# A change to a kernel

A Trainium2 kernel in raw Bass. Each change is traced through the code before it is run; then its result is given, and at the end why.

## The inputs

From the reference program:

~~~python
D_MODEL = 2048
BATCH = 1
SEQ = 512
DEPTH = 2
N_A_LAYERS = DEPTH // 2
N_B_LAYERS = DEPTH - N_A_LAYERS
S5_WIDTH = D_MODEL
S5_GROUP = 16
S5_GROUPS = S5_WIDTH // S5_GROUP
S5_STATE = 64
DT_MIN = 1e-3
DT_MAX = 1e-1
FOX_HEAD_DIM = 128
FOX_HEADS = D_MODEL // FOX_HEAD_DIM
FOX_WIDTH = FOX_HEADS * FOX_HEAD_DIM
Q_BLOCK = 128
RMS_EPS = 1e-6
NEG_INF = -1e30
F32 = jnp.float32
DEPTH_2 = 1
HEAD_DIM = 64
ATT_WIDTH = 1024
RWKV_WIDTH = 1024
MIX_WIDTH = ATT_WIDTH + RWKV_WIDTH
N_ATT_HEADS = ATT_WIDTH // HEAD_DIM
N_RWKV_HEADS = RWKV_WIDTH // HEAD_DIM
DIL_PATTERNS = ((128, 1), (512, 4), (2048, 16))
ATT_BLOCK = 128
ROPE_THETA = 10000.0
DECAY_LORA = 64
AAA_LORA = 64
GATE_LORA = 160
NORM_EPS = 1e-5
LNX_EPS = 64e-5
SHIFT_WIDTH = 3 * RWKV_WIDTH + DECAY_LORA + AAA_LORA + GATE_LORA
IN_WIDTH = 4 * ATT_WIDTH + SHIFT_WIDTH + RWKV_WIDTH
_first_inputs = second_inputs
_narrow_inputs = second_inputs
_drawn_inputs = setup_inputs
def setup_inputs(seed=0):
    out = dict(first_inputs(seed))
    for name, value in second_inputs(seed + 1).items():
        if name != "x":
            out[name + "_2"] = value
    return out
def setup_inputs(seed=0):
    import zlib
    import numpy as np
    out = dict(_drawn_inputs(seed))
    spreads = {}
    factors = {'s5_a_re': 8.0, 's5_b_glu': 5.726}
    for name, (base, spread) in spreads.items():
        noise = np.random.default_rng([zlib.crc32(name.encode()), seed]).standard_normal(out[name].shape)
        drawn = base * np.exp(spread * noise) if base else spread * noise
        out[name] = __import__('jax').numpy.asarray(drawn.astype(out[name].dtype))
    for name, factor in factors.items():
        out[name] = (out[name] * factor).astype(out[name].dtype)
    return out
~~~

## The kernel

This version passes the check below. Parts that the changes do not touch are left out, as marked.

~~~python
import math
from contextlib import ExitStack
import numpy as np
import concourse.bass as bass
from concourse import mybir
F32 = mybir.dt.float32
F32R = mybir.dt.float32r
I32 = mybir.dt.int32
ALU = mybir.AluOpType
ACT = mybir.ActivationFunctionType
AX = mybir.AxisListType
P = 128
T = 512
D = 2048
KT = D // P
SG, SC, SP_ = 128, 16, 64
L = 8
# ... lines 18 to 24 left out
N_GATE = 64
N_FOX = 65
N_FO = 129
N_LORA = 145
N_RWKV = 148
# ... lines 30 to 36 left out
        self.eng, self.sem, self.n, self.i, self.per = eng, sem, 0, None, 0
# ... lines 38 to 47 left out
def bc(ap, axis, shape):
    return ap.unsqueeze(axis).to_broadcast(shape)
def program(nc, a):
    ctx = ExitStack()
    with ctx:
# ... lines 53 to 56 left out
        rhi = sb("rhi", [P, KT, T], F32R)
        rlo = sb("rlo", [P, KT, T], F32R)
        wraw = sb("wraw", [P, 2, D])
        whi = sb("whi", [P, 2, D], F32R)
        wlo = sb("wlo", [P, 2, D], F32R)
        g1 = sb("g1", [P, KT * T])
        g2 = sb("g2", [P, KT * T])
        vec = sb("vec", [P, NVEC])
        ident = sb("ident", [P, P])
        ones = sb("ones", [P, P])
        rstd = sb("rstd", [P, T])
        ssum = sb("ssum", [P, T])
        WKN = 9920
        wk = sb("wk", [P, WKN])
        bank = ctx.enter_context(nc.psum_tensor("bank", [P, 8, 512], F32))
        banks = [bank[:, i, :] for i in range(8)]
        acc = banks[0:2]
        w_in = [sem("w_in0"), sem("w_in1")]
        w_hi = sem("w_hi")
        w_lo = sem("w_lo")
        w_sc = sem("w_sc")
        gemm = sem("gemm")
        evac = sem("evac")
        r_lo = sem("r_lo")
        r_hi = sem("r_hi")
        sq_f = sem("sq_f")
        ssq = sem("ssq")
        st_mm = sem("st_mm")
        st_sd = sem("st_sd")
        st_rd = sem("st_rd")
# ... lines 87 to 98 left out
        def pieces(n):
            ks = k_range(n)
# ... lines 101 to 103 left out
        def columns(n):
            ks = k_range(n)
            return slice(ks[0] * P, (ks[-1] + 1) * P)
        def w_load(sp, n, slot, last=False):
# ... lines 108 to 110 left out
            sp.dma_start(wraw[:, slot, c], of[:, c]).then_inc(w_in[slot], 16)
        def w_load_next(sp, n, slot, last=False):
            sp.wait_ge(w_lo, n - 1)
            w_load(sp, n, slot, last)
        def make_hi(act, n, slot, half, scaled=None):
            if scaled is not None:
                act.wait_ge(w_sc, scaled)
            act.wait_ge(w_in[slot], 16 * half + (80, -48)[slot])
            c = columns(n)
            act.activation(whi[:, slot, c], wraw[:, slot, c], ACT.Copy).then_inc(w_hi, 1)
        def make_lo(pool, n, slot, part=slice(None)):
            pool.wait_ge(w_hi, n + 1)
            for c in pieces(n)[part]:
# ... lines 124 to 144 stand in the diff
        scr_z = nc.dram_tensor("scr_z", [KT, P, T], F32).ap()
        scr_e = nc.dram_tensor("scr_e", [L, SG, 2 * SP_], F32).ap()
        scr_u = nc.dram_tensor("scr_u", [KT, L, P, NCH], F32).ap()
        scr_y = nc.dram_tensor("scr_y", [KT, L, P, NCH], F32).ap()
        def cut(base, plan):
# ... lines 150 to 176 left out
        ps_k, ps_st = banks[6], banks[7]
# ... lines 178 to 212 left out
        x_part = [sem(f"x_part{i}") for i in range(4)]
# ... lines 214 to 221 left out
        def col(base, k):
            if isinstance(k, int):
                return base[:, k * T:(k + 1) * T]
            return base[:, bass.ts(k, T)]
# ... lines 226 to 394 left out
        def quarters(phase):
            for i in range(GT // 2):
                for q in range(2):
                    for r in range(2):
                        half = r ^ phase
# ... lines 400 to 532 left out
        def steps(eng, step, link=None, per=0):
# ... lines 534 to 564 left out
        def power(d, link, outr, outi, inr, ini, mr, mi, t_, sign=ALU.subtract):
# ... lines 566 to 574 left out
        def state_powers(pool, link, ns):
            tmp = m["ta"][:, 0:256]
            for n in ns:
                mr, mi = (s_mr, s_mi) if n == 1 else s_sq[n // 4]
                to, of = slice(L - 2 * n, L - n), slice(L - n, L)
# ... lines 580 to 585 left out
        def parameters(d, link):
# ... lines 587 to 621 left out
            for i, n in ((0, 1), (1, 1), (2, 2), (4, 4)):
# ... lines 623 to 625 left out
                to = slice(i + 1, i + 1 + n)
# ... lines 627 to 648 left out
        def split_hi(act, src, gain, base, square=None, after=None, landed=None, ks=range(KT), at=None):
            for k in ks:
                i = k if at is None else at(k)
                col = src[:, i * T:(i + 1) * T]
# ... lines 653 to 656 left out
                if gain is None:
                    act.activation(rhi[:, k, :], col, ACT.Copy).then_inc(r_hi, 1)
                else:
                    act.activation(rhi[:, k, :], col, ACT.Copy, scale=vec[:, gain + k:gain + k + 1]).then_inc(r_hi, 1)
                if square is not None:
                    sqb, sbase = square
                    wait(act, ssq, sbase + k - 1)
                    act.activation(sqb[k % 2], col, ACT.Square).then_inc(sq_f, 1)
        def split_lo(d, src, gain, base, square=None, ks=range(KT), at=None):
            for k in ks:
                i = k if at is None else at(k)
                col = src[:, i * T:(i + 1) * T]
                d.wait_ge(r_hi, base + k + 1)
                if gain is None:
                    d.tensor_tensor(rlo[:, k, :], col, rhi[:, k, :].bitcast(F32), ALU.subtract).then_inc(r_lo, 1)
                else:
                    d.scalar_tensor_tensor(rlo[:, k, :], col, vec[:, gain + k:gain + k + 1],
# ... lines 674 to 681 stand in the diff
            else:
                d.tensor_tensor(ssum[:, :], ssum[:, :], sqb[k % 2], ALU.add).then_inc(ssq, 1)
# ... lines 684 to 689 stand in the diff
               .then_inc(st_sd, 1)
        def norm_recip(d, link, which, out=None):
            d.wait_ge(st_sd, which + 1)
            d.reciprocal(rstd[:, :] if out is None else out, rstd[:, :]).then_inc(st_rd, 1)
            d.wait_ge(st_rd, which + 1)
        glu_m = sem("glu_m")
        sg_f = [m["t1"], m["t2"]]
        sqb = [m["hs"], m["yg"]]
        h_sc = sem("h_sc")
        h_up = sem("h_up")
        o_sq = sem("o_sq")
# ... lines 701 to 703 left out
        def tile_pairs(eng, n0, n1, body, link=None, per=0):
# ... lines 705 to 716 left out
        def act_hi(act, n, u, h, scaled=None):
# ... lines 718 to 737 left out
        def dve_glu(d, link, n, u, h, j, y):
            d.wait_ge(evac, n + 3)
            link(d.tensor_tensor(sg_f[u], sg_f[u], col(g1, y), ALU.mult))
            d.tensor_tensor(col(g2, j), col(g2, j), sg_f[u], ALU.mult).then_inc(glu_m, 1)
        def act_out(act, n, u, h, j, gain, sbase, permuted, scaled=None):
            act_hi(act, n, u, h, scaled)
            act.wait_ge(gemm, n + 1)
            src, dst, sq = acc[u][:, :], col(g2, j), sqb[u]
            if permuted:
                src = src.rearrange("p (s k) -> p s k", s=L)
                dst = dst.rearrange("p (k s) -> p s k", s=L)
                sq = sq.rearrange("p (k s) -> p s k", s=L)
            wait(act, ssq, sbase + j - 1)
            act.activation(sq, src, ACT.Square).then_inc(o_sq, 1)
            act.activation(dst, src, ACT.Copy, scale=vcol(gain, j)).then_inc(evac, 1)
        def dve_square(d, j, u, sbase, first=False):
            d.wait_ge(o_sq, j + (sbase - 16) // 2 + 1)
            wait(d, ssq, sbase + j)
            if first:
                d.tensor_copy(ssum[:, :], sqb[u]).then_inc(ssq, 1)
            else:
                d.tensor_tensor(ssum[:, :], ssum[:, :], sqb[u], ALU.add).then_inc(ssq, 1)
# ... lines 760 to 772 stand in the diff
                d.wait_ge(h_sc, hbase + k + 1)
# ... lines 774 to 807 stand in the diff
                      ("pt", 1280), ("ccol", 64), ("mx", 4), ("nm", 4), ("sum", 4), ("ri", 4)])
        ones16 = mf["pt"][0:SC, 0:T]
        gz = mf["s"][0:SC, 0:T]
        gl = mf["s"][0:SC, T:2 * T]
        cum = ssum[0:SC, :]
        scr_c = nc.dram_tensor("scr_c", [SC, T], F32).ap()
# ... lines 814 to 818 left out
        fg_t = sem("fg_t")
        fg_cc = sem("fg_cc")
        fc_wr = sem("fc_wr")
        f_nb = sem("f_nb")
# ... lines 823 to 836 left out
        def scale_w(pool, n, slot, half, gain):
            pool.wait_ge(w_in[slot], 16 * half + (80, -48)[slot])
            raw = wraw[:, slot, :].rearrange("p (k c) -> p k c", k=KT)
            for q in range(QUARTERS):
                k = slice(q * KT // QUARTERS, (q + 1) * KT // QUARTERS)
# ... lines 842 to 850 stand in the diff
            link(d.memset(ones16, 1.0))
# ... lines 852 to 857 stand in the diff
            act.wait_ge(fg_z, 1)
            act.activation(gl, gl, ACT.Exp, scale=-1.0).then_inc(fg_e, 1)
            act.wait_ge(fg_e, 1)
            act.activation(gl, gl, ACT.Ln, bias=vec[0:SC, V_ONE:V_ONE + 1]).then_inc(fg_e, 1)
        def gate_pe(pe):
            pe.wait_ge(fg_c, 1)
            for b in range(4):
                ins = pe.transpose(ps_st[:, b * SC:(b + 1) * SC], cum[:, b * P:(b + 1) * P], ident[0:SC, 0:SC])
            ins.then_inc(fg_t, 1)
        def softmax_max(d, link, h):
            d.wait_ge(f_s, h + 1)
            d.wait_ge(f_nb, 16 * h + 16)
            wait(d, f_pt, h)
            for b in range(4):
                bank, at = s_at[b]
                n = (b + 1) * P
                c = mf["ccol"][:, b * SC + h:b * SC + h + 1] if isinstance(h, int) else \
                    mf["ccol"][:, bass.ds(h + b * SC, 1)]
                ins = d.scalar_tensor_tensor(mf["s"][:, tri[b]:tri[b] + n], banks[bank][:, at:at + n], c,
                                             mf["nb"][:, 0:n], ALU.add, ALU.subtract)
            link(ins)
            for b in range(4):
                dg = mf["s"][:, tri[b] + b * P:tri[b] + (b + 1) * P]
                ins = d.tensor_tensor(dg, dg, mask, ALU.add)
            link(ins)
            for b in range(4):
                ins = d.tensor_reduce(mf["mx"][:, b:b + 1], mf["s"][:, tri[b]:tri[b] + (b + 1) * P], AX.X, ALU.max)
            link(ins)
            d.tensor_scalar(mf["nm"], mf["mx"], -1.0, None, ALU.mult).then_inc(f_mx, 1)
        def softmax_divide(d, link, h):
            d.wait_ge(f_e, h + 1)
            link(d.reciprocal(mf["ri"], mf["sum"]))
            for b in range(4):
# ... lines 891 to 913 stand in the diff
            d.tensor_tensor(col(g2, h), banks[6][:, :], mf["zs"], ALU.mult).then_inc(f_g, 1)
        def fox_exp(act, h):
            act.wait_ge(f_mx, h + 1)
            for b in range(4):
                sc = mf["s"][:, tri[b]:tri[b] + (b + 1) * P]
                ins = act.activation(sc, sc, ACT.Exp, bias=mf["nm"][:, b:b + 1], accum_out=mf["sum"][:, b:b + 1])
            ins.then_inc(f_e, 1)
        def fox_silu(act, h):
            act.wait_ge(evac, 4 * h + (N_FOX + 6))
            wait(act, f_g, h)
            act.activation(mf["zs"], mf["zf"], ACT.Silu).then_inc(f_zs, 1)
        def fox_pt(act, h):
            act.wait_ge(f_pt, h + 1)
            wait(act, f_o, h)
            for b in range(4):
                bank, at = p_at[b]
# ... lines 930 to 967 stand in the diff
                    else:
# ... lines 969 to 992 stand in the diff
                w_ = (b + 1) * P
                ins = pe.matmul(banks[bank][:, at:at + w_], mf["qh"][:, b * P:(b + 1) * P], mf["kh"][:, 0:w_],
                                start=True, stop=True)
            ins.then_inc(f_s, 1)
        def fox_transpose(pe, h):
            pe.wait_ge(f_p, h + 1)
            for kb in range(4):
                bank, at = p_at[kb]
                for qb in range(kb, 4):
                    ins = pe.transpose(banks[bank][:, at + (qb - kb) * P:at + (qb - kb + 1) * P],
                                       mf["s"][:, tri[qb] + kb * P:tri[qb] + (kb + 1) * P], ident[:, :])
            ins.then_inc(f_pt, 1)
        def fox_values(pe, h):
            pe.wait_ge(f_pc, h + 1)
            pe.wait_ge(f_vc, h + 1)
            wait(pe, f_g, h)
            for kb in range(4):
                ins = pe.matmul(banks[6][:, kb * P:T], mf["vt"][:, kb * P:(kb + 1) * P],
                                mf["pt"][:, p_tri[kb]:p_tri[kb] + (4 - kb) * P], start=(kb == 0), stop=(kb == 3))
            ins.then_inc(f_o, 1)
# ... lines 1013 to 1038 left out
        lo_u = sem("lo_u")
        lo_a = sem("lo_a")
        rw_in = sem("rw_in")
# ... lines 1042 to 1073 left out
        rw_mu = sem("rw_mu")
        rw_cn = sem("rw_cn")
        rw_cs = sem("rw_cs")
# ... lines 1077 to 1087 stand in the diff
        scr_a = nc.dram_tensor("scr_a", [8, 5, P, T], F32).ap()
        scr_az = nc.dram_tensor("scr_az", [9, P, T], F32).ap()
        a_wr = sem("a_wr")
        a_zs = sem("a_zs")
        xt = cut(wk[:, 6560:], [("rcos", T), ("rsin", T), ("zt2", T), ("zt3", T), ("bias", 1280), ("st", 32)])
        def aside(d, p, i):
            d.wait_ge(gemm, 8 * p + (N_MIX + i + 1))
# ... lines 1095 to 1103 left out
            ins.then_inc(evac, 1)
        def aside_store(sp, p, i):
            sp.wait_ge(evac, 8 * p + (N_MIX + i + 3))
# ... lines 1107 to 1119 left out
        def xb_store(sp, j):
            sp.wait_ge(evac, N_B + j + 3)
            sp.dma_start(scr_x[:, j * T:(j + 1) * T], xb_at(j)).then_inc(xb_out, 16)
        def xb_add(d, j):
            d.wait_ge(gemm, N_B + j + 1)
            d.wait_ge(xb_in[j % 2], 16 * (j // 2) + 16)
            d.tensor_tensor(xb_at(j), xb_at(j), acc[j % 2][:, :], ALU.add).then_inc(evac, 1)
        def rw_inputs(d, link, p, i):
# ... lines 1128 to 1134 stand in the diff
            wait(d, rw_out, p)
            d.tensor_tensor(w["zs"], acc[1][:, :], rstd[:, :], ALU.mult).then_inc(evac, 1)
        def rw_silu(act, p):
            act.wait_ge(evac, 8 * p + (N_RWKV + 6))
# ... lines 1139 to 1142 left out
        def rw_dve(d, link, p, nxt):
# ... lines 1144 to 1170 left out
            d.tensor_tensor(w["kh"], w["k"], w["lw"], ALU.mult).then_inc(rw_op, 1)
# ... lines 1172 to 1174 left out
            def half(x):
# ... lines 1176 to 1428 left out
            def hi(i):
                if nxt or i < 4:
                    act.wait_ge(gemm, n1 + i)
                    make_hi(act, n1 + i + 1, (i + 1) % 2, 4 * p + (N_MIX + 1 + i) // 2)
# ... lines 1433 to 1578 left out
        def at_scores(pe, h):
# ... lines 1580 to 1585 left out
            for b in (3, 2, 1, 0):
# ... lines 1587 to 1590 left out
                to = ab_[hd][bank][:, o:o + n]
# ... lines 1592 to 1604 left out
        def at_exp(act, h, bs):
            hd = h % 2
            for b in bs:
                sc = at[f"s{hd}"][:, tri[b]:tri[b] + (b + 1) * P]
                act.wait_ge(a_mx, 4 * h + 4 - b)
                act.activation(sc, sc, ACT.Exp, scale=-1.0,
                               bias=stat(hd, 0, b, b + 1), accum_out=stat(hd, 1, b, b + 1)).then_inc(a_e, 1)
# ... lines 1612 to 1778 left out
        def dve_last(d, link, n, u, j, sbase, first=False):
# ... lines 1780 to 1796 left out
        def _(sp):
# ... lines 1798 to 1858 left out
            for k in range(KT):
                sp.wait_ge(f_r, k + 1)
                sp.dma_start(a["out"][:, k * T:(k + 1) * T], g1[:, k * T:(k + 1) * T]).then_inc(f_out, 16)
            sp.wait_ge(f_out, 16 * KT)
        @block.gpsimd
        def _(pool):
            pool.memset(ones[:, :], 1.0).then_inc(t_zero, 1)
# ... lines 1866 to 1878 left out
            steps(pool, pool_step)
            tile_pairs(pool, 32, 62, pool_lo)
# ... lines 1881 to 1895 stand in the diff
                rw_pool(pool, p, True)
            rw_pool(pool, 7, False)
            at_pool(pool)
            make_lo(pool, N_W2 + 2, 0)
            make_lo(pool, N_W2 + 3, 1)
            tile_pairs(pool, N_W2 + 4, N_W2 + 16, lambda p, n, u, h, j: make_lo(p, n, u))
        @block.scalar
        def _(act):
# ... lines 1904 to 1913 left out
            act.activation(pre["v8"], p_abs, ACT.Sin, bias=vec[:, V_HPI:V_HPI + 1], scale=-1.0).then_inc(pa_sc, 1)
# ... lines 1915 to 1920 left out
            for k in range(KT):
                if k < KT - 1:
                    act.wait_ge(x_rel, k + 1)
                else:
                    act.wait_ge(gemm, N_GLU)
# ... lines 1926 to 1934 left out
            act.wait_ge(gemm, N_WO)
            split_hi(act, g2, None, 0, after=(glu_m, 0), ks=range(0, 4))
# ... lines 1937 to 1957 stand in the diff
            split_hi(act, g2, None, 0, after=(f_g, 0), ks=range(6, 10))
            fox_pt(act, KT - 1)
            fox_silu(act, KT - 1)
# ... lines 1961 to 1976 stand in the diff
                elif i == 1:
# ... lines 1978 to 1984 stand in the diff
            with act.Fori(0, 7) as p:
                rw_act(act, p, True)
# ... lines 1987 to 1989 left out
            for j in (1, 2, 3):
                act_last(act, N_W2 + j, j % 2, (N_W2 + j) // 2, j)
# ... lines 1992 to 1998 stand in the diff
            d.sem_inc(evac, 2)
            d.sem_inc(a_wr, 16)
            d.wait_ge(cst, 48)
            step_size(d, link)
            split_lo(d, g1, V_G1, 0, (sqb0, 0))
# ... lines 2004 to 2012 left out
            d.wait_ge(gemm, N_GLU)
            d.tensor_tensor(zt, acc[1][:, :], rstd[:, :], ALU.mult).then_inc(evac, 1)
# ... lines 2015 to 2018 left out
            dve_glu(d, link, 46, 0, 23, 14, 10)
            split_lo(d, g2, None, 32, ks=range(0, 4))
# ... lines 2021 to 2037 stand in the diff
            softmax_divide(d, link, KT - 1)
            split_lo(d, g2, None, 64, ks=range(6, 10))
# ... lines 2040 to 2051 stand in the diff
            for i in range(3):
                rw_inputs(d, link, 0, i)
            rw_z(d, 0)
# ... lines 2055 to 2075 left out
        def _(pe):
            pe.wait_ge(cst, 48)
            pe.wait_ge(t_zero, 1)
            project(pe, 0, 0, wait_r=0)
            norm_sum(pe, 0)
            for n in range(1, EARLY):
                project(pe, n, n % 2)
# ... lines 2083 to 2094 stand in the diff
            fox_values(pe, KT - 1)
            project(pe, N_FO, 1, range(10, KT), wait_r=64)
            project(pe, N_FO + 1, 0)
# ... lines 2098 to 2106 stand in the diff
            rw_pe(pe, 7, False)
            at_pe(pe)
            for n in range(N_W2 + 1, N_W2 + 4):
                project(pe, n, n % 2)
            with pe.Fori(0, 6) as i:
                for u in range(2):
                    project(pe, 2 * i + (N_W2 + 4 + u), u)
# ... lines 2114 to 2119 stand in the diff
     [0, 16, 1, 1, 1, 1, 1, 1, 1, 1, 16, 16, 16, 16, 16, 16, 16, 27, 8, 8, 8, 8, 8, 8, 8, 1]).tolist()
def channel_order():
    return np.arange(D).reshape(KT, GT, SC).transpose(0, 2, 1).reshape(D)
# ... lines 2123 to 2131 left out
def lay_out(i):
    po, to = channel_order(), token_order()
# ... lines 2134 to 2155 left out
    vec = np.zeros((P, NVEC), np.float32)
# ... lines 2157 to 2167 left out
    mu = np.asarray(i["shift_mu_2"])[0]
# ... lines 2169 to 2208 left out
def tables():
# ... lines 2210 to 2219 left out
    bias = np.where(count > 0, np.log(np.maximum(count, 1)), -1e30)
    out["abias"] = np.concatenate([-bias[b * P:(b + 1) * P, 0:(b + 1) * P] for b in range(4)], axis=1)
    half = HEAD // 2
# ... lines 2223 to 2229 left out
HEAD = 64
# ... lines 2231 to 2242 left out
~~~

## The check

Each version is built for the chip and then run in the instruction-level simulator with its race detector on. The run must end, and the outputs must be finite and agree with the reference within bounds. A version can fail by a data race, a semaphore race, a deadlock, NaN or inf, wrong values, a read of memory that it has not written, or a refusal by the build. The simulator fills memory that was never written with NaN and refuses most reads of bytes that still belong to an earlier tile. The race detector takes semaphore waits and drains, with what follows from them, as order. Queue order serves between TensorE's matmuls and transposes, except in the row-tile case below; on another engine it does not order a compute instruction's write after an earlier compute instruction's read, whatever the distance. It also counts as data races, when nothing orders them, two engines on one PSUM bank and 32-partition quadrant, reads included; two matmuls from different row tiles of one tiling mode into one bank and quadrant; and two Pool instructions in which different Q7 cores both read or both write the same 16 partitions, the cores being counted from each operand's start partition. A wait on an engine's compute instruction covers its earlier compute instructions. Most reads of SBUF or PSUM bytes last written under another tensor's name are refused, padding included.

## Change 1, to the kernel above

~~~diff
--- before.py
+++ after.py
@@ -124,21 +124,22 @@
                 ins = pool.tensor_tensor(wlo[:, slot, c], wraw[:, slot, c], whi[:, slot, c].bitcast(F32), ALU.subtract)
             if part.stop is None:
                 ins.then_inc(w_lo, 1)
-        def project(pe, n, slot, ks=None, wait_r=None, done=True):
+        def project(pe, n, slot, ks=None, wait_r=None, done=True, to=None, held=None):
             first, last = k_range(n)[0], k_range(n)[-1]
+            out = acc[slot] if to is None else to
             if ks is None:
                 ks = k_range(n)
             if ks[0] == first:
                 pe.wait_ge(w_lo, n + 1)
-                pe.wait_ge(evac, n + 1)
+                pe.wait_ge(evac, n + 1 if held is None else held)
             for k in ks:
                 if wait_r is not None:
                     pe.wait_ge(r_lo, wait_r + k + 1)
                 whk = whi[:, slot, k * P:(k + 1) * P]
                 wlk = wlo[:, slot, k * P:(k + 1) * P]
-                pe.matmul(acc[slot][:, :], whk, rhi[:, k, :], start=(k == first), stop=False)
-                pe.matmul(acc[slot][:, :], whk, rlo[:, k, :], start=False, stop=False)
-                ins = pe.matmul(acc[slot][:, :], wlk, rhi[:, k, :], start=False, stop=(k == last))
+                pe.matmul(out[:, :], whk, rhi[:, k, :], start=(k == first), stop=False)
+                pe.matmul(out[:, :], whk, rlo[:, k, :], start=False, stop=False)
+                ins = pe.matmul(out[:, :], wlk, rhi[:, k, :], start=False, stop=(k == last))
             if ks[-1] == last and done:
                 ins.then_inc(gemm, 1)
             return ins
@@ -674,8 +675,8 @@
                                            rhi[:, k, :].bitcast(F32), ALU.mult, ALU.subtract).then_inc(r_lo, 1)
                 if square is not None:
                     add_square(d, *square, k)
-        def add_square(d, sqb, sbase, k):
-            d.wait_ge(sq_f, sbase + k + 1)
+        def add_square(d, sqb, sbase, k, fbase=None):
+            d.wait_ge(sq_f, (sbase if fbase is None else fbase) + k + 1)
             wait(d, ssq, sbase + k)
             if isinstance(k, int) and k == 0:
                 d.tensor_copy(ssum[:, :], sqb[0]).then_inc(ssq, 1)
@@ -684,6 +685,30 @@
         def norm_sum(pe, which):
             pe.wait_ge(ssq, 16 * which + 16)
             pe.matmul(ps_st[:, :], ones[:, :], ssum[:, :], start=True, stop=True).then_inc(st_mm, 1)
+        def norm_sum_last(pe, which, sq, squares):
+            pe.wait_ge(ssq, 16 * which + 15)
+            for b in range(4):
+                pe.matmul(ps_st[:, b:b + 1], ssum[:, b * P:(b + 1) * P], ones[:, 0:1], start=(b == 0), stop=False)
+            pe.wait_ge(o_sq, squares)
+            for b in range(4):
+                ins = pe.matmul(ps_st[:, b:b + 1], sq[:, b * P:(b + 1) * P], ones[:, 0:1], start=False, stop=(b == 3))
+                if b == 2:
+                    ins.then_inc(ssq, 1)
+            ins.then_inc(st_mm, 1)
+        def norm_root_by_token(act, eps, value):
+            act.wait_ge(st_mm, value)
+            act.activation(rstd[:, 0:4], ps_st[:, 0:4], ACT.Sqrt, bias=vec[:, eps:eps + 1], scale=1.0 / D)\
+               .then_inc(st_sd, 1)
+        def norm_diagonal(d, link, which):
+            d.wait_ge(st_sd, which + 1)
+            link(d.reciprocal(rstd[:, 0:4], rstd[:, 0:4]))
+            d.tensor_tensor(ssum.rearrange("p (b t) -> p b t", b=4), bc(ident[:, :], 1, [P, 4, P]),
+                            bc(rstd[:, 0:4], 2, [P, 4, P]), ALU.mult).then_inc(st_rd, 1)
+        def norm_spread(pe, which):
+            pe.wait_ge(st_rd, which + 1)
+            pe.matmul(banks[6], ones[:, :], ssum[:, :], start=True, stop=True).then_inc(st_mm, 1)
+        def root_table(act):
+            act.activation(rstd[:, 8:9], vec[:, V_ONE:V_ONE + 1], ACT.Sqrt)
         def norm_root(act, eps, ready, value):
             act.wait_ge(ready, value)
             act.activation(rstd[:, :], ps_st[:, :], ACT.Sqrt, bias=vec[:, eps:eps + 1], scale=1.0 / D)\
@@ -760,13 +785,21 @@
         def dve_out_squares(d, n0, sbase):
             dve_square(d, 0, n0 % 2, sbase, first=True)
             dve_square(d, 1, (n0 + 1) % 2, sbase)
-            with d.Fori(0, 7) as i:
+            with d.Fori(0, 6) as i:
                 for u in range(2):
                     dve_square(d, 2 * i + (2 + u), (n0 + u) % 2, sbase)
-        def residual_and_split(d, n, hbase, rgain, rbase):
+            dve_square(d, 14, n0 % 2, sbase)
+        def low_part(eng, k, rgain):
+            c = col(g1, k)
+            if rgain is None:
+                return eng.tensor_tensor(rlo[:, k, :], c, rhi[:, k, :].bitcast(F32), ALU.subtract)
+            return eng.scalar_tensor_tensor(rlo[:, k, :], c, vec[:, rgain + k:rgain + k + 1],
+                                            rhi[:, k, :].bitcast(F32), ALU.mult, ALU.subtract)
+        def residual_and_split(d, n, hbase, rgain, rbase, spread):
             def scaled(k):
                 d.tensor_tensor(banks[2 + k % 2], col(g2, k), banks[6], ALU.mult).then_inc(h_sc, 1)
             d.wait_ge(evac, n + 2)
+            d.wait_ge(st_mm, spread)
             scaled(0)
             for k in range(KT):
                 c = col(g1, k)
@@ -774,34 +807,89 @@
                 d.tensor_tensor(c, c, banks[2 + k % 2], ALU.add).then_inc(h_up, 1)
                 if k < KT - 1:
                     scaled(k + 1)
-                if rgain is None and k >= K_DVE:
-                    continue
-                d.wait_ge(r_hi, rbase + k + 1)
-                if rgain is None:
-                    d.tensor_tensor(rlo[:, k, :], c, rhi[:, k, :].bitcast(F32), ALU.subtract).then_inc(r_lo, 1)
-                else:
-                    d.scalar_tensor_tensor(rlo[:, k, :], c, vec[:, rgain + k:rgain + k + 1],
-                                           rhi[:, k, :].bitcast(F32), ALU.mult, ALU.subtract).then_inc(r_lo, 1)
-        def split_rest(pool, rbase):
+                if k < K_DVE:
+                    d.wait_ge(r_hi, rbase + k + 1)
+                    low_part(d, k, rgain).then_inc(r_lo, 1)
+        def add_squares(d, sbase, fbase):
+            for k in range(KT):
+                add_square(d, sqb, sbase, k, fbase)
+        w_part, w_rel, h_gain = x_part[0], x_part[1], x_part[2]
+        PIECE = (6, 10, 14, 15)
+        def quarter(q):
+            return slice(q * T, (q + 1) * T)
+        def hi_piece(act, n, slot, q, base):
+            if q < 3:
+                act.wait_ge(w_rel, base + q + 1)
+            else:
+                act.wait_ge(gemm, n - 1)
+            ins = act.activation(whi[:, slot, quarter(q)], wraw[:, slot, quarter(q)], ACT.Copy)
+            if q < 3:
+                ins.then_inc(w_part, 1)
+            else:
+                ins.then_inc(w_hi, 1)
+        def lo_piece(pool, n, slot, q, base):
+            if q < 3:
+                pool.wait_ge(w_part, base + q + 1)
+            else:
+                pool.wait_ge(w_hi, n + 1)
+            ins = pool.tensor_tensor(wlo[:, slot, quarter(q)], wraw[:, slot, quarter(q)],
+                                     whi[:, slot, quarter(q)].bitcast(F32), ALU.subtract)
+            if q == 3:
+                ins.then_inc(w_lo, 1)
+        def split_rest(pool, gained, rbase, n, slot, base):
             pool.wait_ge(r_lo, rbase + K_DVE)
             for k in range(K_DVE, KT):
                 pool.wait_ge(r_hi, rbase + k + 1)
-                pool.tensor_tensor(rlo[:, k, :], col(g1, k), rhi[:, k, :].bitcast(F32), ALU.subtract).then_inc(r_lo, 1)
-        def project_summing(pe, n, slot, r_base, sq_base):
-            for k in range(KT):
-                project(pe, n, slot, range(k, k + 1), wait_r=r_base)
-                pe.wait_ge(sq_f, sq_base + k + 1)
-                pe.matmul(ps_st[:, :], ones[:, :], sqb[k % 2], start=(k == 0), stop=(k == KT - 1)).then_inc(ssq, 1)
-        def split_after_update(act, rgain, hbase, sbase):
+                if gained:
+                    pool.wait_ge(h_gain, 16 + k - K_DVE + 1)
+                    pool.tensor_tensor(rlo[:, k, :], sqb[k % 2], rhi[:, k, :].bitcast(F32), ALU.subtract)\
+                        .then_inc(r_lo, 1)
+                else:
+                    low_part(pool, k, None).then_inc(r_lo, 1)
+                if k in PIECE:
+                    lo_piece(pool, n, slot, PIECE.index(k), base)
+        def scale_blocks(act, n, slot, q, gain):
+            act.wait_ge(w_in[slot], 16 * (n // 2) + (80, -48)[slot])
+            for k in range(4 * q, 4 * q + 4):
+                c = wraw[:, slot, k * P:(k + 1) * P]
+                ins = act.activation(c, c, ACT.Copy, scale=vec[:, gain + k:gain + k + 1])
+            ins.then_inc(w_sc, 1)
+        def split_after_update(act, rgain, hbase, n, slot, base, scaled=False):
+            if not scaled:
+                act.wait_ge(w_in[slot], 16 * (n // 2) + (80, -48)[slot])
             for k in range(KT):
                 c = g1[:, k * T:(k + 1) * T]
                 act.wait_ge(h_up, hbase + k + 1)
                 if rgain is None:
                     act.activation(rhi[:, k, :], c, ACT.Copy).then_inc(r_hi, 1)
                 else:
-                    act.activation(rhi[:, k, :], c, ACT.Copy, scale=vec[:, rgain + k:rgain + k + 1]).then_inc(r_hi, 1)
+                    g = vec[:, rgain + k:rgain + k + 1]
+                    act.activation(rhi[:, k, :], c, ACT.Copy, scale=g).then_inc(r_hi, 1)
+                    if k >= K_DVE:
+                        if k >= K_DVE + 2:
+                            act.wait_ge(r_lo, 80 + k - 1)
+                        act.activation(sqb[k % 2], c, ACT.Copy, scale=g).then_inc(h_gain, 1)
+                if scaled and 2 <= k <= 5:
+                    scale_blocks(act, n, slot, k - 2, V_GKV)
+                if scaled and k in (8, 9, 11, 12):
+                    scale_blocks(act, n + 1, 1 - slot, (8, 9, 11, 12).index(k), V_GPRE)
+                if k in PIECE:
+                    q = PIECE.index(k)
+                    if scaled:
+                        act.wait_ge(w_sc, 3 + q)
+                    hi_piece(act, n, slot, q, base)
+        def squares(act, fbase, sbase):
+            for k in range(KT):
                 wait(act, ssq, sbase + k - 1)
-                act.activation(sqb[k % 2], c, ACT.Square).then_inc(sq_f, 1)
+                act.activation(sqb[k % 2], g1[:, k * T:(k + 1) * T], ACT.Square).then_inc(sq_f, 1)
+        def project_pair(pe, n, slot, to, r_base):
+            for k in range(KT + LAG):
+                if k < KT:
+                    ins = project(pe, n, slot, range(k, k + 1), wait_r=r_base, to=to[0])
+                    if k in (3, 7, 11):
+                        ins.then_inc(w_rel, 1)
+                if k >= LAG:
+                    project(pe, n + 1, 1 - slot, range(k - LAG, k - LAG + 1), to=to[1])
         q4 = [k * P for k in range(4)]
         tri = [0, 128, 384, 768]
         mf = cut(wk, [("kh", T), ("qh", T), ("vf", T), ("vt", T), ("zf", T), ("zs", T), ("nb", T), ("s", 1280),
@@ -842,9 +930,10 @@
                 g = vec[:, gain + q * KT // QUARTERS:gain + (q + 1) * KT // QUARTERS]
                 ins = pool.tensor_tensor(raw[:, k, :], raw[:, k, :], bc(g, 2, [P, KT // QUARTERS, P]), ALU.mult)
             ins.then_inc(w_sc, 1)
+        def gate_begin(d):
+            d.wait_ge(gemm, N_GATE + 1)
+            d.tensor_tensor(gz, banks[4][0:SC, :], rstd[0:SC, :], ALU.mult).then_inc(evac, 1)
         def gate_dve(d, link):
-            d.wait_ge(gemm, N_GATE + 1)
-            d.tensor_tensor(gz, acc[0][0:SC, :], rstd[0:SC, :], ALU.mult).then_inc(evac, 1)
             d.wait_ge(evac, N_GATE + 3)
             link(d.tensor_scalar(gz, gz, vec[0:SC, V_BF:V_BF + 1], None, ALU.add))
             d.scalar_tensor_tensor(gl, gz, -1.0, gz, ALU.mult, ALU.max).then_inc(fg_z, 1)
@@ -852,6 +941,7 @@
             d.wait_ge(fg_e, 2)
             link(d.scalar_tensor_tensor(gz, gz, 0.0, gl, ALU.min, ALU.subtract))
             d.tensor_tensor_scan(cum, ones16, gz, 0.0, ALU.mult, ALU.add).then_inc(fg_c, 1)
+        def gate_end(d):
             d.wait_ge(fg_t, 1)
             d.tensor_copy(mf["ccol"], ps_st[:, 0:64]).then_inc(fg_cc, 1)
         def gate_act(act):
@@ -891,23 +981,27 @@
                 sc = mf["s"][:, tri[b]:tri[b] + (b + 1) * P]
                 ins = d.tensor_scalar(sc, sc, mf["ri"][:, b:b + 1], None, ALU.mult)
             ins.then_inc(f_p, 1)
-        def fox_dve(d, link, h, prev):
+        def fox_kv(d, h, k_in, v_in):
             n = 4 * h + N_FOX
-            if prev:
-                softmax_max(d, link, h - 1)
-                softmax_divide(d, link, h - 1)
             d.wait_ge(gemm, n + 1)
-            d.tensor_tensor(mf["kh"], acc[1][:, :], rstd[:, :], ALU.mult).then_inc(evac, 1)
+            d.tensor_tensor(mf["kh"], k_in[:, :], rstd[:, :], ALU.mult).then_inc(evac, 1)
             d.wait_ge(gemm, n + 2)
             wait(d, f_vt, h)
-            d.tensor_tensor(mf["vf"], acc[0][:, :], rstd[:, :], ALU.mult).then_inc(evac, 1)
-            d.wait_ge(gemm, n + 3)
+            d.tensor_tensor(mf["vf"], v_in[:, :], rstd[:, :], ALU.mult).then_inc(evac, 1)
+        def fox_q(d, h):
+            d.wait_ge(gemm, 4 * h + (N_FOX + 3))
             d.scalar_tensor_tensor(mf["qh"], acc[1][:, :], P ** -0.5, rstd[:, :], ALU.mult, ALU.mult)\
              .then_inc(evac, 1)
-            if prev:
-                gate_out(d, h - 1)
-            d.wait_ge(gemm, n + 4)
+        def fox_z(d, h):
+            d.wait_ge(gemm, 4 * h + (N_FOX + 4))
             d.tensor_tensor(mf["zf"], acc[0][:, :], rstd[:, :], ALU.mult).then_inc(evac, 1)
+        def fox_dve(d, link, h):
+            softmax_max(d, link, h - 1)
+            softmax_divide(d, link, h - 1)
+            fox_kv(d, h, acc[1], acc[0])
+            fox_q(d, h)
+            gate_out(d, h - 1)
+            fox_z(d, h)
         def gate_out(d, h):
             d.wait_ge(f_o, h + 1)
             d.wait_ge(f_zs, h + 1)
@@ -930,38 +1024,40 @@
                 n = (4 - b) * P
                 ins = act.activation(mf["pt"][:, p_tri[b]:p_tri[b] + n], banks[bank][:, at:at + n], ACT.Copy)
             ins.then_inc(f_pc, 1)
-        def fox_act(act, h, prev, first=False):
+        def fox_act(act, h):
             n = 4 * h + N_FOX
             last = isinstance(h, int) and h == KT - 1
             def hi(i, scaled=True):
                 act.wait_ge(gemm, n + i)
                 half = 2 * h + (N_FOX + 1 + i) // 2
-                make_hi(act, n + i + 1, (i + 1 + 1) % 2, half, 4 * h + (i + 3) if scaled else None)
-            if not first:
-                hi(0)
-            if prev:
-                fox_exp(act, h - 1)
-                fox_silu(act, h - 1)
+                make_hi(act, n + i + 1, (i + 1 + 1) % 2, half, 4 * h + (i + 9) if scaled else None)
+            hi(0)
+            fox_exp(act, h - 1)
+            fox_silu(act, h - 1)
             hi(1)
-            if prev:
-                fox_pt(act, h - 1)
+            fox_pt(act, h - 1)
             hi(2)
             hi(3, not last)
+            fox_vt(act, h)
+        def fox_vt(act, h):
             act.wait_ge(f_vt, h + 1)
             wait(act, f_o, h)
             act.activation(mf["vt"], banks[5][:, :], ACT.Copy).then_inc(f_vc, 1)
-        def fox_pool(pool, h, last=False):
+        def fox_pool(pool, h, first=False, last=False):
             n = 4 * h + N_FOX
             for i in range(4):
+                if first and i == 0:
+                    continue
                 make_lo(pool, n + i + 1, i % 2)
                 if not (last and i >= 2):
                     gain = [V_GPRE, V_GPRE, V_GKV, V_GKV][i]
                     scale_w(pool, n + i + 2, (i + 1) % 2, 2 * h + (N_FOX + i + 2) // 2, gain)
         def fox_sp(sp, h):
+            first = isinstance(h, int) and h == 0
             for i in range(4):
                 w_load_next(sp, 4 * h + (N_FOX + 2 + i), (i + 1) % 2)
-                if i == 1:
-                    if isinstance(h, int) and h == 0:
+                if i == (3 if first else 1):
+                    if first:
                         sp.wait_ge(fg_c, 1)
                         sp.dma_start(scr_c, cum).then_inc(fc_wr, 16)
                         sp.wait_ge(fc_wr, 16)
@@ -969,24 +1065,34 @@
                         sp.wait_ge(f_mx, h)
                     row = scr_c[h:h + 1, :] if isinstance(h, int) else scr_c[bass.ds(h, 1), :]
                     sp.dma_start(mf["nb"], row.to_broadcast([P, T])).then_inc(f_nb, 16)
-        def fox_pe(pe, h, prev):
-            n = 4 * h + N_FOX
-            project(pe, n, 1)
-            project(pe, n + 1, 0)
-            if prev:
-                fox_transpose(pe, h - 1)
-            if isinstance(h, int) and h == 0:
-                gate_pe(pe)
-            project(pe, n + 2, 1)
-            if prev:
-                fox_values(pe, h - 1)
-            pe.wait_ge(evac, n + 4)
+        def fox_turn_v(pe, h):
+            pe.wait_ge(evac, 4 * h + (N_FOX + 4))
             wait(pe, f_vc, h)
             for b in range(4):
                 ins = pe.transpose(banks[5][:, b * P:(b + 1) * P], mf["vf"][:, b * P:(b + 1) * P], ident[:, :])
             ins.then_inc(f_vt, 1)
+        def fox_first(pe):
+            n = N_FOX
+            project(pe, n + 1, 0, to=banks[3], held=N_GATE + 2)
+            project(pe, n + 2, 1, range(0, 4), held=N_GATE + 2)
+            norm_sum(pe, 2)
+            project(pe, n + 2, 1, range(4, KT))
+            project(pe, n + 3, 0, held=N_GATE + 2)
+            fox_turn_v(pe, 0)
+            gate_pe(pe)
+            fox_scores(pe, 0)
+        def fox_pe(pe, h):
+            n = 4 * h + N_FOX
+            project(pe, n, 1)
+            project(pe, n + 1, 0)
+            fox_transpose(pe, h - 1)
+            project(pe, n + 2, 1)
+            fox_values(pe, h - 1)
+            fox_turn_v(pe, h)
             project(pe, n + 3, 0)
-            pe.wait_ge(evac, n + 5)
+            fox_scores(pe, h)
+        def fox_scores(pe, h):
+            pe.wait_ge(evac, 4 * h + (N_FOX + 5))
             wait(pe, f_pc, h)
             for b in range(4):
                 bank, at = s_at[b]
@@ -1077,11 +1183,11 @@
         rw_vr = sem("rw_vr")
         rw_sd = sem("rw_sd")
         rw_out = sem("rw_out")
-        def shift_mix(d, link, n, slot, mu, out, done, before):
+        def shift_mix(d, link, n, src, mu, out, done, before):
             u = w["u"]
             wait(d, *before)
             d.wait_ge(gemm, n + 1)
-            d.tensor_tensor(u[:, 1:T + 1], acc[slot][:, :], rstd[:, :], ALU.mult).then_inc(evac, 1)
+            d.tensor_tensor(u[:, 1:T + 1], src[:, :], rstd[:, :], ALU.mult).then_inc(evac, 1)
             d.wait_ge(evac, n + 3)
             link(d.tensor_tensor(out, u[:, 0:T], u[:, 1:T + 1], ALU.subtract))
             d.scalar_tensor_tensor(out, out, mu, u[:, 1:T + 1], ALU.mult, ALU.add).then_inc(done, 1)
@@ -1128,7 +1234,7 @@
             n = 8 * p + (N_RWKV + i)
             mu = vec[:, V_MU + 3 * p + 3 + i:V_MU + 3 * p + 4 + i] if isinstance(p, int) else \
                 vec[:, bass.ds(3 * p + (V_MU + 3 + i), 1)]
-            shift_mix(d, link, n, i % 2, mu, w["rkv"[i]], rw_in, (rw_in, 3 * p + i))
+            shift_mix(d, link, n, acc[i % 2], mu, w["rkv"[i]], rw_in, (rw_in, 3 * p + i))
         def rw_z(d, p):
             n = 8 * p + (N_RWKV + 3)
             d.wait_ge(gemm, n + 1)
@@ -1881,15 +1987,15 @@
             for n in (62, 63):
                 make_lo(pool, n + 1, 1 - n % 2)
                 scale_w(pool, n + 2, n % 2, (n + 2) // 2, V_GKV)
-            make_lo(pool, 65, 1)
-            scale_w(pool, 66, 0, 33, V_GKV)
-            split_rest(pool, 48)
-            with pool.Fori(0, KT - 1) as h:
+            make_lo(pool, N_FOX, 1)
+            split_rest(pool, False, 48, N_FOX + 1, 0, 16)
+            fox_pool(pool, 0, first=True)
+            with pool.Fori(1, KT - 1) as h:
                 fox_pool(pool, h)
             fox_pool(pool, KT - 1, last=True)
             tile_pairs(pool, 130, 146, lambda p, n, u, h, j: make_lo(p, n, u))
             make_lo(pool, 146, 0)
-            make_lo(pool, 147, 1)
+            split_rest(pool, True, 80, 147, 1, 19)
             tile_pairs(pool, 148, 152, lambda p, n, u, h, j: make_lo(p, n, u))
             make_lo(pool, 152, 0)
             with pool.Fori(0, 7) as p:
@@ -1937,21 +2043,27 @@
             act_glu(act, 47, 1, 23, 15, more=False)
             split_hi(act, g2, None, 0, after=(glu_m, 0), ks=range(4, KT))
             tile_pairs(act, 48, 62, lambda act, n, u, h, j: act_out(act, n, u, h, j, V_GPOST0, 16, True))
-            for n in (62, 63):
-                act_out(act, n, n % 2, n // 2, n - 48, V_GPOST0, 16, True, scaled=(n - 62) or None)
-            norm_root(act, V_EPS6, st_mm, 2)
+            act_out(act, 62, 0, 31, 14, V_GPOST0, 16, True)
+            root_table(act)
+            act_out(act, 63, 1, 31, 15, V_GPOST0, 16, True, scaled=1)
+            norm_root_by_token(act, V_EPS6, 2)
             act.wait_ge(gemm, N_GATE)
-            make_hi(act, 65, 1, 32, 2)
-            split_after_update(act, None, 0, 32)
-            norm_root(act, V_EPS6, ssq, 48)
-            act.wait_ge(gemm, N_FOX)
-            make_hi(act, N_FOX + 1, 0, (N_FOX + 1) // 2, 3)
+            make_hi(act, N_FOX, 1, 32, 2)
+            split_after_update(act, None, 0, N_FOX + 1, 0, 16, scaled=True)
+            act.wait_ge(gemm, N_FOX + 1)
+            make_hi(act, N_FOX + 2, 1, (N_FOX + 2) // 2, 10)
+            squares(act, 16, 32)
+            act.wait_ge(gemm, N_FOX + 2)
+            make_hi(act, N_FOX + 3, 0, (N_FOX + 3) // 2, 11)
+            norm_root(act, V_EPS6, st_mm, 4)
             gate_act(act)
-            fox_act(act, 0, False, first=True)
-            fox_act(act, 1, True)
+            act.wait_ge(gemm, N_FOX + 3)
+            make_hi(act, N_FOX + 4, 1, (N_FOX + 4) // 2, 12)
+            fox_vt(act, 0)
+            fox_act(act, 1)
             with act.Fori(2, KT - 1) as h:
-                fox_act(act, h, True)
-            fox_act(act, KT - 1, True)
+                fox_act(act, h)
+            fox_act(act, KT - 1)
             act.wait_ge(gemm, N_FO)
             split_hi(act, g2, None, 0, after=(f_g, 0), ks=range(0, 6))
             fox_exp(act, KT - 1)
@@ -1961,16 +2073,22 @@
             split_hi(act, g2, None, 0, after=(f_g, 0), ks=range(10, KT))
             act_out(act, N_FO, 1, N_FO // 2, 0, V_GPOST1, 48, False)
             tile_pairs(act, N_FO + 1, N_LORA - 1, lambda act, n, u, h, j: act_out(act, n, u, h, j + 1, V_GPOST1, 48, False))
+            root_table(act)
             act_out(act, N_LORA - 1, 0, (N_LORA - 1) // 2, 15, V_GPOST1, 48, False)
-            norm_root(act, V_EPS6, st_mm, 3)
+            norm_root_by_token(act, V_EPS6, 5)
             act.wait_ge(gemm, N_LORA)
             make_hi(act, N_LORA + 1, 0, (N_LORA + 1) // 2)
-            split_after_update(act, V_G2, 16, 64)
-            norm_root(act, V_EPS5, ssq, 80)
+            split_after_update(act, V_G2, 16, N_LORA + 2, 1, 19)
+            act.wait_ge(gemm, N_LORA + 2)
+            make_hi(act, N_LORA + 3, 0, (N_LORA + 3) // 2)
+            squares(act, 32, 64)
+            act.wait_ge(gemm, N_LORA + 3)
+            make_hi(act, N_LORA + 4, 1, (N_LORA + 4) // 2)
+            norm_root(act, V_EPS5, st_mm, 7)
             for i in range(3):
-                n = N_LORA + i + 1
-                act.wait_ge(gemm, n)
-                make_hi(act, n + 1, (n + 1) % 2, (n + 1) // 2)
+                if i == 1:
+                    act.wait_ge(gemm, N_LORA + 4)
+                    make_hi(act, N_LORA + 5, 0, (N_LORA + 5) // 2)
                 act.wait_ge(lo_u, i + 1)
                 if i == 0:
                     act.activation(w["wa"][0:CH, :], w["wa"][0:CH, :], ACT.Tanh).then_inc(lo_a, 1)
@@ -1978,7 +2096,7 @@
                     act.activation(w["sg0"], w["sg0"], ACT.Sigmoid).then_inc(lo_a, 1)
                 else:
                     act.activation(w["sg1"][0:32, :], w["sg1"][0:32, :], ACT.Sigmoid).then_inc(lo_a, 1)
-            for i in range(1, 4):
+            for i in range(2, 4):
                 n = N_RWKV + i
                 act.wait_ge(gemm, n)
                 make_hi(act, n + 1, (n + 1) % 2, (n + 1) // 2)
@@ -1992,7 +2110,7 @@
             tile_pairs(act, N_W2 + 4, N_W2 + 14, lambda act, n, u, h, j: act_last(act, n, u, h, j + 4))
             act_last(act, N_W2 + 14, 0, N_W2 // 2 + 7, 14)
             act_last(act, N_W2 + 15, 1, N_W2 // 2 + 7, 15, more=False)
-            norm_root(act, V_EPS5, st_mm, 4)
+            norm_root(act, V_EPS5, st_mm, 8)
         @block.vector
         def _(d):
             link = Chain(d, vch)
@@ -2021,17 +2139,22 @@
             dve_glu(d, link, 47, 1, 23, 15, 11)
             split_lo(d, g2, None, 32, ks=range(4, KT))
             dve_out_squares(d, N_WO, 16)
-            norm_recip(d, link, 1, banks[6])
+            norm_diagonal(d, link, 1)
             d.wait_ge(x_in, 64)
-            residual_and_split(d, N_GATE, 0, None, 48)
+            residual_and_split(d, N_GATE, 0, None, 48, 3)
+            add_squares(d, 32, 16)
             norm_recip(d, link, 2)
+            gate_begin(d)
+            fox_kv(d, 0, banks[5], banks[3])
             gate_dve(d, link)
+            fox_q(d, 0)
+            fox_z(d, 0)
+            gate_end(d)
             d.wait_ge(msk_in, 16)
-            fox_dve(d, link, 0, False)
-            fox_dve(d, link, 1, True)
+            fox_dve(d, link, 1)
             with d.Fori(2, KT) as h:
                 link.enter(h - 2, 4)
-                fox_dve(d, link, h, True)
+                fox_dve(d, link, h)
                 link.leave(KT - 2)
             softmax_max(d, link, KT - 1)
             split_lo(d, g2, None, 64, ks=range(0, 6))
@@ -2040,12 +2163,13 @@
             gate_out(d, KT - 1)
             split_lo(d, g2, None, 64, ks=range(10, KT))
             dve_out_squares(d, N_FO, 48)
-            norm_recip(d, link, 3, banks[6])
-            residual_and_split(d, N_LORA, 16, V_G2, 80)
+            norm_diagonal(d, link, 3)
+            residual_and_split(d, N_LORA, 16, V_G2, 80, 6)
+            add_squares(d, 64, 32)
             norm_recip(d, link, 4)
             link(d.memset(w["u"][:, 0:1], 0.0))
             for i, name in enumerate(("wa", "sg0", "sg1")):
-                shift_mix(d, link, N_LORA + i, (N_LORA + i) % 2, vec[:, V_MU + i:V_MU + i + 1], w[name], lo_u, (lo_u, i))
+                shift_mix(d, link, N_LORA + i, banks[(4, 5, 3)[i]], vec[:, V_MU + i:V_MU + i + 1], w[name], lo_u, (lo_u, i))
             d.wait_ge(lo_u, 3)
             d.wait_ge(x_out, 64)
             d.wait_ge(p6_in, 96)
@@ -2083,12 +2207,13 @@
             steps(pe, pe_step)
             pe_tiles(pe, N_GLU, N_WO, 16)
             pe_tiles(pe, N_WO, N_GATE, 32)
-            norm_sum(pe, 1)
-            project_summing(pe, N_GATE, 0, 48, 16)
-            fox_pe(pe, 0, False)
-            fox_pe(pe, 1, True)
+            norm_sum_last(pe, 1, sqb[1], 16)
+            norm_spread(pe, 1)
+            project_pair(pe, N_GATE, 0, banks[4:6], 48)
+            fox_first(pe)
+            fox_pe(pe, 1)
             with nc.Fori(2, KT, engines=[pe.engine], hint_back_edge=True) as h:
-                fox_pe(pe, h, True)
+                fox_pe(pe, h)
             project(pe, N_FO, 1, range(0, 6), wait_r=64)
             fox_transpose(pe, KT - 1)
             project(pe, N_FO, 1, range(6, 10), wait_r=64)
@@ -2098,9 +2223,15 @@
             with pe.Fori(0, 7) as i:
                 for u in range(2):
                     project(pe, 2 * i + (N_FO + 2 + u), (N_FO + u) % 2)
-            norm_sum(pe, 3)
-            project_summing(pe, N_LORA, 1, 80, 32)
-            for n in range(N_LORA + 1, N_RWKV + 4):
+            norm_sum_last(pe, 3, sqb[0], 32)
+            norm_spread(pe, 3)
+            project_pair(pe, N_LORA, 1, banks[4:6], 80)
+            project(pe, N_LORA + 2, 1, to=banks[3], held=N_LORA + 2)
+            project(pe, N_RWKV, 0, range(0, 4), held=N_LORA + 2)
+            norm_sum(pe, 4)
+            project(pe, N_RWKV, 0, range(4, KT))
+            project(pe, N_RWKV + 1, 1, held=N_LORA + 2)
+            for n in (N_RWKV + 2, N_RWKV + 3):
                 project(pe, n, n % 2)
             with nc.Fori(0, 7, engines=[pe.engine], hint_back_edge=True) as p:
                 rw_pe(pe, p, True)
@@ -2114,6 +2245,7 @@
             norm_sum(pe, 5)
 DVE_U_LINKS = 22
 K_DVE = 4
+LAG = 3
 RW_LINKS = 18
 (V_G1, V_SGN, V_HPI, V_EPS6, V_EPS5, V_RND, V_RNM, V_ONE, V_BF, V_BG, V_GPOST0, V_GKV, V_GPRE, V_GPOST1, V_G2, V_GF,
  V_MU, V_W0, V_A0, V_KK, V_KA, V_RK, V_LG, V_LB, V_EPSL, NVEC) = np.cumsum(
~~~

### Trace

1. Hunks in order.
- `project` gains `to` (output bank) and `held` (evac value).
- `add_square` gains `fbase`.
- New: `norm_sum_last`, `norm_root_by_token`, `norm_diagonal`, `norm_spread`, `root_table` (ps_st = bank 7, bank 6, ssum, rstd, st_mm, st_sd, st_rd, ssq).
- `dve_out_squares` stops at square 14; `residual_and_split` takes `spread`; `split_rest`, `hi_piece`, `lo_piece`, `scale_blocks`, `split_after_update` split weights in quarters, with `x_part[0..2]` as w_part, w_rel, h_gain.
- `project_pair` and `add_squares` (with `norm_sum`) replace `project_summing`; `squares` takes ACT's squares out of `split_after_update`.
- Gate and fox functions are cut up; head 0 uses banks 4, 5, 3; `fox_sp` moves the first nb load to i = 3.
- `shift_mix` takes a bank.
- The Pool, ACT, DVE and PE programs are reordered to match.

2. Does `norm_sum_last` accumulate correctly? `start=(b == 0)` clears the bits of bank 7 over all quadrants; columns 1 to 3 then overwrite on first write, and the second loop adds. The Trainium skill's PSUM page states this clearing for the whole bank. Output column b holds the token sums of block b. Waits: ssq 31 after squares 0..14 (16+15), o_sq 16; for which=3, 63 and 32, matching `j + (sbase - 16)//2 + 1`. The last square sits in sqb[63%2]=sqb[1] and sqb[144%2]=sqb[0], as passed.

3. The ssq increment is on b == 2 while b == 3 still reads sq. Could `squares` k=1 (ssq 32) overwrite sqb[1] too early? ACT has already passed `norm_root_by_token`'s st_mm 2, which b == 3 raises. Likewise ssum is rewritten by `norm_diagonal` only after st_sd 2. Closed.

4. Spread: ssum[p,b,t] = ident[p,t]*rstd[p,b]; ones.T times it gives rstd of token 128b+t in every partition of bank 6. st_mm runs 1 (norm 0), 2, 3, 4 (`norm_sum(pe, 2)`), 5, 6, 7, 8; the waits are 2, 3, 4, 5, 6, 7, 8. st_rd and st_sd remain which+1. DVE reads one PSUM input (bank 6) in `scaled`, so that is legal. `ssum.rearrange` is called on what `sb` returns; that line is left out, and tensors offer rearrange.

5. `root_table` writes rstd[:, 8:9] early. Who still reads rstd? DVE's last reads precede its squares; `act_out` 62 waited ssq 16+13 = 29, and n=143 waited 48+13 = 61. The later whole-tile write by `norm_root` follows st_mm, which follows o_sq from ACT after the root. Nothing overlaps.

6. Weight 66 in quarters, slot 0, base 16. PE raises w_rel at k = 3, 7, 11 to 17, 18, 19; ACT at k = 6, 10, 14 waits those, so whi[0] quarter q has been read by gemm 64; quarter 3 waits gemm 65. Quarters are 512 columns = four k blocks. Pool writes wlo after w_part 17..19, then w_hi 67, giving w_lo 67. The base presumes x_part at 16; its loads are left out. The second pass uses 19, which follows from three increments.

7. Is there a wait cycle in step 6? ACT k=6 needs PE k=3, which needs r_lo 52, all from DVE. Pool k=6 waits w_part 17 only after its own r_lo. ACT k=14 needs PE k=11, r_lo 60, from Pool k=11, which needs lo_piece 1 (ACT k=10, PE k=7). At k=15 ACT's r_hi precedes its gemm 65 wait. PE's lagged gemm 65 needs w_lo 66, from `make_lo(pool, N_FOX, 1)` ahead of `split_rest`, fed by ACT's earlier `make_hi`. No cycle.

8. w_sc: Pool gives 1, 2. ACT's `scale_blocks` at k = 2..5 gives 3..6 for weight 66 (V_GKV), at 8, 9, 11, 12 gives 7..10 for weight 67 (V_GPRE). hi pieces wait 3+q, ordering the in-place write before the read. `make_hi` 67 waits 10. Pool then gives 11 (68), 12 (69), 13 (70); waits are 11, 12, and 4h+9 = 13 at h=1, 14 for 71. At h=15 the last scaled is 128, matching `hi(2)`. Weight 67's load needs only w_lo 66.

9. PSUM at the gate. Banks 4 and 5 take 64 and 65; 65 waits evac 66. `fox_first` puts 66 into bank 3, which DVE's residual used through k=15: PE has r_lo 64, from Pool, from r_hi, from h_up 16, raised by the read of bank 3. 67 in acc[1] and 68 in acc[0] need 63 and 62 evacuated: evac 66 covers both. 69 waits evac 70 and 70 waits 71, as usual.

10. Head 0 evac: gate 67, k 68, v 69, q 70, z 71. `fox_turn_v` waits 69 and rewrites bank 5 after k was read at 68; `fox_scores` waits 70, after banks 3 and 4 were read. Bank 7: `gate_pe` waits fg_c, behind st_sd 3.

11. Head 0 deadlock? ACT: make_hi 67 (gemm 66), squares, make_hi 68 (gemm 67), norm_root (st_mm 4), gate_act, make_hi 69 (gemm 68). PE: 66, four blocks of 67, norm_sum (ssq 48), rest of 67, 68. ssq 48 needs squares, which precede ACT's gemm 67 wait; 66 needs w_lo 67 only. DVE's `fox_kv` needs gemm 67, then gate_dve, then fg_c before `gate_pe`. SP loads 68, 69, 70 ahead of its fg_c wait. It drains.

12. Gained split at N_LORA. ACT writes sqb[k%2] for k ≥ 4; from k=6 it waits r_lo 80+k-1, meaning Pool finished k-2. Pool waits 16+k-3. Pool's `tensor_tensor` has SBUF operands only. `squares` later rewrites sqb after gemm 147, which includes r_lo 96, so Pool's last reads are over. sq_f 33..48 and ssq 65..80 agree with fbase 32, sbase 64.

13. LORA banks: 145 in 4, 146 in 5, 147 in 3, read by `banks[(4, 5, 3)[i]]`. 148 and 149 use acc[0], acc[1], last holding 144 and 143, held at 147. 150 waits evac 151, after the three LORA shift_mix reads and that of 148. The hi sequence is 146, 147 (pieces), 148, 149, 150 at i == 1, 151, 152: none missing. The i == 1 wait on gemm 149 needs only PE's 148.

14. `add_squares` k=0 rewrites ssum after DVE passed st_mm 3 or 6, so the spread's read is done. kh in wk, possibly over sqb, is written after st_sd 3, behind the last square's read.

15. Every count traced agrees. The riskiest access is the sqb rewrite beside the b == 3 matmul, closed by ACT's st_mm wait; next the reuse of bank 3, closed by r_lo 64. Residual doubt lies in the left-out SP lines and the x_part starting values. The forecast is a pass.

Verdict before the run: it passes the check (chance of passing: 82 in 100).

### Result

The version failed with a data race.

~~~text
RaceCondition: Single-core race (core 0)
READ(wk) without proper synchronization with prior op WRITE(wk) which is DVE instruction #721, but this READ is only synchronized with DVE instructions through #719.
Prior Instruction I-4946 : DVE TensorCopy wait:S[fg_t]>=1 out=[dt.float32@wk_set+6144:[[9920, 128], [1, 64]]] in=[dt.float32@bank_set+3584:[[4096, 128], [1, 64]]]  update:S[fg_cc]++1
Current Instruction I-4950 : DVE TensorScalarPtr wait:S[f_nb]>=16 out=[dt.float32@wk_set+3584:[[9920, 128], [1, 128]]] in=[dt.float32@bank_set+1920:[[4096, 128], [1, 128]], dt.float32@wk_set+6144:[[9920, 128], [1, 1]], dt.float32@wk_set+3072:[[9920, 128], [1, 128]]] op0=AluOpType.add reverse0=False op1=AluOpType.subtract reverse1=False apply_transpose=False is_tensor_scalar_addr=False is_scalar_tensor_tensor=True is_tensor_tensor_scan=False negate_second_output=False 
~~~

## Trying a fix

The prior op, DVE #721, is `gate_end`'s `tensor_copy` into `mf["ccol"]` (wk+6144), raising `fg_cc`. The current op is the first `scalar_tensor_tensor` of `softmax_max(d, link, 0)`, which takes wk+6144 as its scalar but is ordered only behind DVE #719. Before the change the copy preceded `fox_q`; `fox_scores` waits for that head's evac 70, so `f_s` 1 covered the copy. Now it follows `fox_q` and `fox_z`, and evac 70 comes from before it. `f_nb` follows `fg_c`, also earlier; the `fg_t` and `msk_in` waits do not count the copy. DVE queue order does not make its result visible. DVE can wait for the copy's own increment. `gate_end` is the place, because it covers all four reads and every later head without moving the copy back.

~~~diff
--- before.py
+++ after.py
@@ -945,4 +945,5 @@
             d.wait_ge(fg_t, 1)
             d.tensor_copy(mf["ccol"], ps_st[:, 0:64]).then_inc(fg_cc, 1)
+            d.wait_ge(fg_cc, 1)
         def gate_act(act):
             act.wait_ge(fg_z, 1)
~~~

The copy alone raises `fg_cc` among the printed lines, so waiting for 1 orders it before every `ccol` read and cannot block. No count or space changes. The head 0 scores had already run without a complaint about bank 7, so their banks likely avoid the copy's source. The later heads and the whole N_LORA pass have not yet run under the detector; a fault hidden there, in `sqb` reuse or left-out lines, is the main risk. Chance of passing: 80 in 100.

The patched version passed the check.

The pass confirms that the wait orders the `ccol` copy before its reads, and that neither the later heads nor the N_LORA pass held a second fault that the check reports; the patched version was not run on a chip. The patch cures the race and keeps the new order. A wait just before `fox_dve(d, link, 1)` would serve too.

## Why change 1 failed

The check's rule decides: on DVE a read after a write needs a wait or drain, not queue order. The Trainium skill's Vector page agrees that the pipeline flush does not make such a read safe, and reports stale `[P,1]` scalars. Before the change, the copy's place ahead of `fox_q` protected these lines, since a wait on an engine's compute instruction covers its earlier compute instructions. Whether a chip would suffer is unclear: the score matmuls may give the copy time.

The trace in hindsight. No step followed `ccol`. Step 1 says only that the gate and fox functions "are cut up"; step 10 counts `evac` and PSUM banks; step 11 looks for deadlock. The move of `gate_end(d)` behind `fox_q(d, 0)` and `fox_z(d, 0)` was thus not tested for the reader of its output.

Step 10 had the numbers at hand: it assigns 70 to q and 71 to z, and has `fox_scores` wait for 70. A look at what DVE still had to write after q would have led to the copy. Step 15's "Every count traced agrees" speaks of counts, and the missing order here was not among them. Its forecast of a pass was false, and the risks and doubts that it lists leave out the `ccol` read that failed. The patched version adds that order and leaves the counts of steps 10 and 11 as they were.

To carry over. When a write moves later past instructions whose completion released its reader through another engine, trace the reader's waits back and check that they still reach the moved write. A later reader on the same engine needs this too: between compute instructions the check takes queue order as enough only for TensorE's matmuls and transposes, and there not for matmuls from different row tiles of one tiling mode into one bank and quadrant.
